# A change to a kernel

A Trainium2 kernel in Tile for eight cores. Each change is traced through the code before it is run; then its result is given, and at the end why.

## The inputs

From the reference program:

~~~python
D_MODEL = 1024
BATCH = 1
SEQ = 256
DEPTH = 1
RET_HEADS = 8
RET_QK_DIM = 64
RET_V_DIM = 128
RET_CHUNK = 128
ROPE_BASE = 10000.0
MOBA_HEADS = 8
MOBA_HEAD_DIM = 64
MOBA_BLOCK = 256
MOBA_TOPK = 3
MOBA_Q_CHUNK = 32
REL_BUCKETS = 32
REL_MAX_DIST = 2048
PEER_HEADS = 8
PEER_N_KEYS = 128
PEER_N_EXPERTS = PEER_N_KEYS * PEER_N_KEYS
PEER_QUERY_DIM = 256
PEER_TOPK = 16
PEER_TOKEN_CHUNK = 128
NORM_EPS = 1e-6
NEG_INF = -1e30
RET_QK_W = RET_HEADS * RET_QK_DIM
RET_V_W = RET_HEADS * RET_V_DIM
MOBA_W = MOBA_HEADS * MOBA_HEAD_DIM
IN_SIZES = (RET_QK_W, RET_QK_W, RET_V_W, RET_V_W, MOBA_W, MOBA_W, MOBA_W, D_MODEL, D_MODEL)
IN_WIDTH = sum(IN_SIZES)
kernel_name = "hybrid_retention_moba_peer_layer"
_drawn_inputs = setup_float32
def setup_float32(seed: int = 0) -> dict:
    key = jax.random.key(0)
    ks = jax.random.split(key, 14)
    f32 = jnp.float32
    nrm = lambda k, shape, scale: jax.random.normal(k, shape, f32) * scale
    return {
        "x": nrm(ks[0], (BATCH, SEQ, D_MODEL), 1.0),
        "mix_norm_g": 1.0 + nrm(ks[1], (DEPTH, D_MODEL), 0.1),
        "w_in": nrm(ks[2], (DEPTH, D_MODEL, IN_WIDTH), D_MODEL ** -0.5),
        "ret_w_branch": nrm(ks[3], (DEPTH, RET_V_W, D_MODEL), RET_V_W ** -0.5),
        "moba_q_gain": 1.0 + nrm(ks[4], (DEPTH, MOBA_HEAD_DIM), 0.1),
        "moba_k_gain": 1.0 + nrm(ks[5], (DEPTH, MOBA_HEAD_DIM), 0.1),
        "moba_w_branch": nrm(ks[6], (DEPTH, MOBA_W, D_MODEL), MOBA_W ** -0.5),
        "rel_bias": nrm(ks[7], (REL_BUCKETS, MOBA_HEADS), 0.5),
        "w_out": nrm(ks[8], (DEPTH, D_MODEL, D_MODEL), D_MODEL ** -0.5),
        "ffn_norm_g": 1.0 + nrm(ks[9], (DEPTH, D_MODEL), 0.1),
        "peer_w_q": nrm(ks[10], (DEPTH, D_MODEL, PEER_HEADS * PEER_QUERY_DIM), D_MODEL ** -0.5),
        "peer_sub_keys": nrm(ks[11], (DEPTH, PEER_HEADS, 2, PEER_N_KEYS, PEER_QUERY_DIM // 2), (PEER_QUERY_DIM // 2) ** -0.5),
        "peer_u": nrm(ks[12], (DEPTH, PEER_N_EXPERTS, D_MODEL), D_MODEL ** -0.5),
        "peer_v": nrm(ks[13], (DEPTH, PEER_N_EXPERTS, D_MODEL), D_MODEL ** -0.5),
    }
def setup_float32(seed=0):
    import zlib
    import numpy as np
    out = dict(_drawn_inputs(seed))
    spreads = {}
    factors = {'moba_q_gain': 6.11,
     'moba_k_gain': 5.314,
     'ffn_norm_g': 8.0,
     'peer_w_q': 3.923,
     'peer_sub_keys': 3.931,
     'peer_u': 4.33,
     'peer_v': 3.913}
    for name, (base, spread) in spreads.items():
        noise = np.random.default_rng([zlib.crc32(name.encode()), seed]).standard_normal(out[name].shape)
        drawn = base * np.exp(spread * noise) if base else spread * noise
        out[name] = __import__('jax').numpy.asarray(drawn.astype(out[name].dtype))
    for name, factor in factors.items():
        out[name] = (out[name] * factor).astype(out[name].dtype)
    return out
def setup_inputs():
    return {k: jnp.asarray(v).astype(jnp.bfloat16) for k, v in setup_float32(0).items()}
~~~

## The kernel

This version passes the check below.

~~~python
import math
import numpy as np
import ml_dtypes
import concourse.bass as bass
import concourse.tile as tile
from concourse import mybir
DT = mybir.dt
BF, F16, F32, U32, I32 = DT.bfloat16, DT.float16, DT.float32, DT.uint32, DT.int32
AF = mybir.ActivationFunctionType
OP = mybir.AluOpType
AX = mybir.AxisListType
ALL = ("core_a", "core_b", "hbm")
GROUPS = [list(range(8))]
EPS = 1e-6
NEG = -1e30
def input_shard_spec():
    return {
        "ret_w_branch": (None, None, ALL),
        "moba_w_branch": (None, None, ALL),
        "rel_bias": (None, ALL),
        "w_out": (None, None, ALL),
        "peer_w_q": (None, None, ALL),
        "peer_sub_keys": (None, ALL, None, None, None),
        "peer_u": (None, ALL, None),
        "peer_v": (None, ALL, None),
    }
def _tables():
    bf = ml_dtypes.bfloat16
    half = 32
    inv = np.float32(10000.0) ** (-np.arange(half, dtype=np.float32) / np.float32(half))
    ang = np.arange(256, dtype=np.float32)[:, None] * inv[None, :].astype(np.float32)
    c, s = np.cos(ang), np.sin(ang)
    rope = np.stack([np.concatenate([c, c], 1), np.concatenate([-s, s], 1)], 1)
    rope = rope.reshape(2, 128, 2, 64).transpose(1, 0, 2, 3)
    lg = np.log1p(-np.exp2(-5.0 - np.arange(8, dtype=np.float64)))
    rel = np.arange(256)[None, :] - np.arange(256)[:, None]
    dec = np.where(rel >= 0, np.exp(np.maximum(rel, 0)[None] * lg[:, None, None]), 0.0)
    dec = np.concatenate([dec[:, :128, :], dec[:, 128:, 128:]], 2) / 8
    n = np.arange(256)
    nf = np.maximum(n, 1).astype(np.float32)
    large = 16 + (np.log(nf / np.float32(16)) / np.float32(math.log(2048 / 16)) * np.float32(16)).astype(np.int32)
    bucket = np.where(n < 16, n, np.minimum(large, 31))
    oh = np.zeros((33, 384), np.float32)
    for m in range(384):
        if m <= 255:
            oh[bucket[255 - m], m] = 1
        else:
            oh[32, m] = 1
    eye = np.eye(128, dtype=np.float32)
    return dict(
        rope=np.ascontiguousarray(rope.astype(np.float16)),
        dec=dec.astype(np.float16),
        oh=oh.astype(bf),
        eye32=eye,
        eyes=np.stack([eye, eye[::-1]], 1).astype(bf),
        esel=np.concatenate([np.concatenate([np.zeros((128, 128 * c)), eye, np.zeros((128, 896 - 128 * c))], 1) for c in range(8)], 1).astype(bf),
        io16=np.tile(np.arange(128, dtype=np.float32), (128, 1)).astype(np.float16),
        iof=np.tile(np.arange(16, dtype=np.float32), (128, 1)),
    )
def kernel(tc, ins, outs):
    nc = tc.nc
    out = outs[0]
    tab = {k: nc.inline_tensor(v, name="tab_" + k) for k, v in _tables().items()}
    pid = nc.partition_id()
    ET = mybir.EngineType
    with (
        tc.sbuf_pool(name="big", bufs=1) as big,
        tc.sbuf_pool(name="wk", bufs=2) as wk,
        tc.sbuf_pool(name="ub", bufs=4) as ub,
        tc.psum_pool(name="tp", bufs=2) as tp,
        tc.psum_pool(name="mm", bufs=4) as mm,
        tc.psum_pool(name="pa", bufs=2) as pa,
        tc.tile_pool(name="dr", bufs=1, space=bass.MemoryType.DRAM) as dr,
        tc.manual_schedule(engines={ET.PE, ET.DVE, ET.Activation, ET.SP}),
    ):
        v, a, g, pe = nc.vector, nc.scalar, nc.gpsimd, nc.tensor
        def B(name, shape, dtype, tag=None):
            return big.tile(shape, dtype, name=name, tag=tag or name)
        def MM(name, shape=(128, 512), dtype=F32):
            return mm.tile(list(shape), dtype, name=name, tag="mm")
        def TP(name, shape, dtype):
            return tp.tile(list(shape), dtype, name=name, tag="tp")
        wz = B("wz", [128, 128], BF)
        v.memset(wz[:], 0.0)
        def warm(n):
            pwz = pa.tile([128, 512], F32, name="pwz", tag="pa")
            for _ in range(n):
                pe.matmul(pwz[:, 0:128], wz[:], wz[:], start=True, stop=True)
        warm(24)
        wrm = B("wrm", [128, 2], F32)
        v.memset(wrm[:], 0.0)
        a.activation(wrm[:, 1:2], wrm[:, 0:1], AF.Exp)
        x_sb = B("x_sb", [128, 2, 1024], BF)
        xv = ins["x"][0].rearrange("(a p) d -> p a d", p=128)
        eyes = B("eyes", [128, 2, 128], BF)
        oh = B("oh", [33, 384], BF)
        grow = B("grow", [11, 128], BF)
        v.memset(grow[:], 0.0)
        rb = B("rb", [33, 1], BF)
        v.memset(rb[32:33, :], NEG)
        nc.sync.dma_start(x_sb[:, 0, :], xv[:, 0, :])
        a.dma_start(eyes[:], tab["eyes"][:])
        a.dma_start(grow[0:8, :], ins["mix_norm_g"][0].rearrange("(k p) -> k p", p=128))
        nc.sync.dma_start(x_sb[:, 1, :], xv[:, 1, :])
        g.dma_start(rb[0:32, :], ins["rel_bias"][:])
        a.dma_start(oh[:], tab["oh"][:])
        g.dma_start(grow[8:9, :], ins["ffn_norm_g"][:, bass.ds(pid * 128, 128)])
        g.dma_start(grow[9:10, 0:64], ins["moba_q_gain"][:])
        g.dma_start(grow[10:11, 0:64], ins["moba_k_gain"][:])
        w_in = ins["w_in"][0].rearrange("(k p) n -> p k n", p=128)
        w_sb = B("w_sb", [128, 8, 832], BF, "t16")
        segs = [(3072, 64, 0), (3584, 64, 64), (0, 64, 128), (512, 64, 192), (4096, 64, 256),
                (1024, 128, 320), (2048, 128, 448), (4608, 128, 576), (5632, 128, 704)]
        def load_w(lo, hi):
            for src, wd, dst in segs[lo:hi]:
                nc.sync.dma_start(w_sb[:, :, dst:dst + wd], w_in[:, :, bass.ds(pid * wd + src, wd)])
        load_w(0, 2)
        w16 = B("w16", [1, 384], BF)
        wdram = dr.tile([1, 384], BF, name="wdram")
        hank = B("hank", [128, 256], BF)
        eye32 = B("eye32", [128, 128], F32)
        rope = B("rope", [128, 2, 2, 64], F16)
        dec = B("dec", [128, 384], F16)
        xo = B("xo", [128, 2, 128], BF)
        wr = B("wr", [128, 8, 128], BF)
        wm = B("wm", [128, 4, 128], BF)
        keys = B("keys", [128, 2, 128], BF)
        wq = B("wq", [128, 8, 256], BF)
        wo = B("wo", [128, 8, 128], BF)
        iof = B("iof", [128, 16], F32)
        io16 = B("io16", [128, 128], F16)
        iot = B("iot", [128, 128, 16], F16)
        u_in = ins["peer_u"][0].rearrange("(j p) d -> p j d", p=128)
        u_sb = {}
        v_sb = B("v_sb", [128, 16, 1024], BF)
        v_in = ins["peer_v"][0].rearrange("(j p) d -> p j d", p=128)
        gscr = dr.tile([1, 64], F16, name="gscr")
        ngate = [0]
        def gate(ap):
            n = ngate[0]
            ngate[0] += 1
            nc.sync.dma_start(gscr[0:1, 2 * n:2 * n + 2], ap)
        QCH = (0, 1, 2, 6, 7)
        u_q = ins["peer_u"][0].rearrange("(c e j) (q x) -> c q j e x", c=8, j=32, q=4)
        def load_u(c):
            ut = ub.tile([128, 2, 1024], BF, name="u_sb")
            if c in QCH:
                for q in range(4):
                    nc.sync.dma_start(ut[q * 32:(q + 1) * 32].rearrange("p t (e x) -> p (t e) x", e=4), u_q[c, q])
            else:
                nc.sync.dma_start(ut[:], u_in[:, 2 * c:2 * c + 2, :])
            u_sb[c] = ut
        ident, anti = eyes[:, 0, :], eyes[:, 1, :]
        id16 = B("id16", [128, 128], F16)
        g.tensor_copy(id16[:], ident)
        ones32 = B("ones32", [128, 128], F32)
        g.memset(ones32[:], 1.0)
        ones16 = B("ones16", [128, 128], F16)
        g.memset(ones16[:], 1.0)
        onesb = B("onesb", [128, 1], BF)
        g.memset(onesb[:], 1.0)
        nhalf = B("nhalf", [128, 4], F32)
        g.memset(nhalf[:], -0.5)
        def prsqrt(ap, add):
            v.tensor_scalar(ap, ap, add, None, OP.add)
            g.tensor_tensor(ap, ap, nhalf[:, 0:2], OP.pow)
        ss = B("ss", [128, 2], F32)
        rstd = B("rstd", [128, 2], F32)
        rsh = B("rsh", [128, 2], F32)
        e2 = B("e2", [128, 2], F32)
        def xsq(t):
            junk = wk.tile([128, 1024], BF, name="junk", bufs=1)
            a.activation(junk[:], x_sb[:, t, :], AF.Square, scale=1.0 / 32, accum_out=ss[:, t:t + 1])
        xsq(0)
        xsq(1)
        g.tensor_scalar(rstd[:], ss[:], EPS, None, OP.add)
        g.tensor_tensor(rstd[:], rstd[:], nhalf[:, 0:2], OP.pow)
        xgs = [B("xg%d" % t, [128, 8, 128], F32, "xg%d" % t) for t in range(2)]
        xh = B("xh", [128, 8, 256], F16, "t4a")
        xl = B("xl", [128, 8, 256], F16, "t4b")
        pts = []
        pg = MM("pg", (128, 16), BF)
        gT = B("gT", [128, 16], F32)
        gT2 = B("gT2", [128, 16], F32)
        pe.transpose(pg[:, 0:8], grow[0:8, :], ident[0:8, 0:8])
        v.tensor_copy(gT[:, 0:8], pg[:, 0:8])
        for t in range(2):
            pt = TP("pt", [128, 8, 128], BF)
            for k in range(8):
                pe.transpose(pt[:, k, :], x_sb[:, t, k * 128:(k + 1) * 128], ident)
            pts.append(pt)
        pw = MM("pw")
        pe.matmul(pw[0:1, 0:384], rb[:], oh[:], start=True, stop=True)
        warm(10)
        for t in range(2):
            v.tensor_tensor(xgs[t][:], pts[t][:], gT[:, 0:8, None].to_broadcast([128, 8, 128]), OP.mult)
            a.copy(xh[:, :, t * 128:(t + 1) * 128], xgs[t][:])
        a.copy(w16[:], pw[0:1, 0:384])
        nc.sync.dma_start(eye32[:], tab["eye32"][:])
        load_w(2, 4)
        nc.sync.dma_start(rope[:], tab["rope"][:])
        load_w(4, 6)
        nc.sync.dma_start(wdram[:], w16[:])
        nc.sync.dma_start(dec[:], tab["dec"][bass.ds(pid, 1)].rearrange("a p n -> p (a n)"))
        load_w(6, 7)
        hs_ = wdram[:]
        nc.sync.dma_start(hank[:], bass.AP(tensor=hs_.tensor, offset=hs_.offset, ap=[[1, 128], [1, 256]]))
        load_w(7, 9)
        nc.sync.dma_start(xo[:], xv[:, :, bass.ds(pid * 128, 128)])
        nc.sync.dma_start(wr[:], ins["ret_w_branch"][0].rearrange("(p k) n -> p k n", k=8))
        nc.sync.dma_start(wm[:], ins["moba_w_branch"][0].rearrange("(p k) n -> p k n", k=4))
        nc.sync.dma_start(keys[:], ins["peer_sub_keys"][0, 0].rearrange("c n d -> n c d"))
        nc.sync.dma_start(wq[:], ins["peer_w_q"][0].rearrange("(k p) n -> p k n", p=128))
        nc.sync.dma_start(wo[:], ins["w_out"][0].rearrange("(p k) n -> p k n", k=8))
        nc.sync.dma_start(io16[:], tab["io16"][:])
        nc.sync.dma_start(iof[:], tab["iof"][:])
        v.tensor_tensor(xl[:, :, 0:128], xgs[0][:], xh[:, :, 0:128], OP.subtract)
        v.tensor_scalar(e2[:], ss[:], EPS, EPS, OP.add, OP.mult)
        v.tensor_scalar(rsh[:], rstd[:], 0.5, None, OP.mult)
        v.tensor_tensor(xl[:, :, 128:256], xgs[1][:], xh[:, :, 128:256], OP.subtract)
        ts_ = [slice(t * 128, (t + 1) * 128) for t in range(2)]
        vv = B("vv", [128, 2, 192], F16)
        qkn = B("qkn", [128, 2, 128], F32)
        hq = [B("hq%d" % t, [128, 2], F32) for t in range(2)]
        rqk = B("rqk", [128, 2, 128], F16)
        psA = [MM("psA%d" % t) for t in range(2)]
        psBq = MM("psBq", (128, 2, 128))
        psBv = MM("psBv", (128, 2, 192))
        psBg = pa.tile([128, 2, 128], F32, name="psBg", tag="pa")
        def amm(t, src, start):
            for k in range(8):
                pe.matmul(psA[t][:, 0:128], src[:, k, ts_[t]], w_sb[:, k, 0:128], start=(start and k == 0), stop=(not start and k == 7))
        def bmm(ps, t, lo, hi):
            for k in range(8):
                pe.matmul(ps[:, t, :], xh[:, k, ts_[t]], w_sb[:, k, lo:hi], start=(k == 0), stop=(k == 7))
        diag = B("diag", [128, 2, 128], F32)
        gk = B("gk", [64, 1], F32)
        amm(0, xh, True)
        bmm(psBq, 0, 128, 256)
        a.activation(rqk[:, 0, :], psBq[:, 0, :], AF.Copy, scale=rstd[:, 0:1])
        amm(1, xh, True)
        pg2 = TP("pg2", (128, 16), BF)
        pe.transpose(pg2[:, 0:11], grow[:], ident[0:11, 0:11])
        v.tensor_copy(gT2[:, 0:11], pg2[:, 0:11])
        v.scalar_tensor_tensor(gk[:], gT2[0:64, 9:10], 0.125, gT2[0:64, 10:11], OP.mult, OP.mult)
        amm(0, xl, False)
        bmm(psBq, 1, 128, 256)
        def sqs(t):
            junk2 = wk.tile([128, 2, 64], F32, name="junk2")
            for c in range(2):
                a.activation(junk2[:, c, :], psA[t][:, c * 64:(c + 1) * 64], AF.Square, scale=0.125, accum_out=hq[t][:, c:c + 1])
        def hqp(t):
            v.tensor_scalar(hq[t][:], hq[t][:], e2[:, t:t + 1], None, OP.add)
            g.tensor_tensor(hq[t][:], hq[t][:], nhalf[:, 0:2], OP.pow)
        def qnorm(t):
            v.tensor_tensor(qkn[:, t, :].rearrange("p (c d) -> p c d", c=2),
                            psA[t][:, 0:128].rearrange("p (c d) -> p c d", c=2),
                            hq[t][:, :, None].to_broadcast([128, 2, 64]), OP.mult)
        m1 = B("m1", [128, 2, 2, 64], F32)
        m2 = B("m2", [128, 2, 2, 64], F32)
        rqk16 = B("rqk16", [128, 2, 2, 64], F16)
        def rotary(t, part):
            r3 = rqk[:, t, :].rearrange("p (c d) -> p c d", c=2)
            if part:
                v.tensor_tensor(rqk16[:, t], m1[:, t], m2[:, t], OP.add)
                return
            v.tensor_tensor(m1[:, t], r3, rope[:, t, 0:1, :].to_broadcast([128, 2, 64]), OP.mult)
            for h in range(2):
                o_, i_ = slice(h * 32, h * 32 + 32), slice(32 - h * 32, 64 - h * 32)
                v.tensor_tensor(m2[:, t, :, o_], r3[:, :, i_], rope[:, t, 1:2, o_].to_broadcast([128, 2, 32]), OP.mult)
        rotary(0, 0)
        sqs(0)
        a.activation(rqk[:, 1, :], psBq[:, 1, :], AF.Copy, scale=rstd[:, 1:2])
        amm(1, xl, False)
        rotary(0, 1)
        hqp(0)
        sqs(1)
        qT = B("qT", [64, 256], F32)
        kT = B("kT", [64, 256], F32)
        rT = B("rT", [64, 2, 256], F16)
        prt = TP("prt", [128, 2, 256], F16)
        pq = [TP("pqk0", [128, 256], F32), MM("pqk1", (128, 256))]
        def qkT(t, part):
            if part == 0:
                for c in range(2):
                    pe.transpose(pq[c][0:64, ts_[t]], qkn[:, t, c * 64:(c + 1) * 64], eye32[:])
                a.copy(qT[:, ts_[t]], pq[0][0:64, ts_[t]])
            else:
                v.tensor_scalar(kT[:, ts_[t]], pq[1][0:64, ts_[t]], gk[:], None, OP.mult)
        def rtT(t):
            for c in range(2):
                pe.transpose(prt[0:64, c, ts_[t]], rqk16[:, t, c, :], id16[:])
            a.copy(rT[:, :, ts_[t]], prt[0:64, :, ts_[t]])
        rtT(0)
        bmm(psBv, 0, 256, 448)
        rotary(1, 0)
        hqp(1)
        qnorm(0)
        rotary(1, 1)
        warm(4)
        a.activation(vv[:, 0, :], psBv[:, 0, :], AF.Copy, scale=rstd[:, 0:1])
        qkT(0, 0)
        rtT(1)
        bmm(psBv, 1, 256, 448)
        qnorm(1)
        qkT(0, 1)
        qkT(1, 0)
        qkT(1, 1)
        psr = pa.tile([128, 512], F32, name="psr", tag="pa")
        rs16 = B("rs16", [128, 384], F16)
        pe.matmul(psr[:, 0:256], rT[:, 1, 0:128], rT[:, 0, :], start=True, stop=True)
        pe.matmul(psr[:, 256:384], rT[:, 1, 128:256], rT[:, 0, 128:256], start=True, stop=True)
        a.activation(vv[:, 1, :], psBv[:, 1, :], AF.Copy, scale=rstd[:, 1:2])
        psS = [MM("psS%d" % t) for t in range(2)]
        def logits(t):
            n = 128 * (t + 1)
            pe.matmul(psS[t][:, 0:n], qT[:, t * 128:(t + 1) * 128], kT[:, 0:n], start=True, stop=False)
            pe.matmul(psS[t][:, 0:n], anti, hank[:, 256 - n:256], start=False, stop=True)
        nms = [wk.tile([128, 1], F32, name="nm") for _ in range(2)]
        zs = [wk.tile([128, 1], F32, name="z") for _ in range(2)]
        p32s = [wk.tile([128, 256], F32, name="p32") for _ in range(2)]
        p16s = [wk.tile([128, 256], F16, name="p16") for _ in range(2)]
        def smax(t):
            v.tensor_reduce(nms[t][:], psS[t][:, 0:128 * (t + 1)], AX.X, OP.max, negate=True)
        def sexp(t):
            n = 128 * (t + 1)
            a.activation(p32s[t][:, 0:n], psS[t][:, 0:n], AF.Exp, bias=nms[t][:], accum_out=zs[t][:])
        def snorm(t):
            n = 128 * (t + 1)
            v.reciprocal(zs[t][:], zs[t][:])
            v.tensor_scalar(p16s[t][:, 0:n], p32s[t][:, 0:n], zs[t][:], None, OP.mult)
        logits(0)
        v.tensor_tensor(rs16[:], psr[:, 0:384], dec[:], OP.mult)
        smax(0)
        sexp(0)
        logits(1)
        smax(1)
        sexp(1)
        pso = psr[:, 0:256].rearrange("p (t c) -> p t c", t=2)
        pe.matmul(pso[:, 0, :], rs16[:, 0:128], vv[:, 0, 64:192], start=True, stop=True)
        pe.matmul(pso[:, 1, :], rs16[:, 128:256], vv[:, 0, 64:192], start=True, stop=False)
        pe.matmul(pso[:, 1, :], rs16[:, 256:384], vv[:, 1, 64:192], start=False, stop=True)
        bmm(psBg, 0, 448, 576)
        bmm(psBg, 1, 448, 576)
        psG = [MM("psG%d" % c) for c in range(2)]
        def gates(c):
            for k in range(8):
                pe.matmul(psG[c][:, 0:256], w_sb[:, k, 576 + c * 128:704 + c * 128], xh[:, k, :], start=(k == 0), stop=(k == 7))
        gates(0)
        mvar = B("mvar", [128, 2, 2], F32)
        for t in range(2):
            st = wk.tile([128, 6], F32, name="st")
            v.bn_stats(st[:], pso[:, t, :])
            v.bn_aggr(mvar[:, t, :], st[:])
        prsqrt(mvar[:, :, 1], EPS)
        snorm(0)
        snorm(1)
        th = B("th", [128, 2, 128], F32)
        s1 = B("s1", [128, 2, 128], F32)
        for t in range(2):
            a.activation(th[:, t, :], psBg[:, t, :], AF.Tanh, scale=rsh[:, t:t + 1])
        for t in range(2):
            a.activation(diag[:, t, :], eye32[:], AF.Copy, scale=rstd[:, t:t + 1])
        pT = B("pT", [128, 3, 128], F16)
        ptp = TP("ptp", [128, 3, 128], F16)
        for t in range(2):
            for j in range(t + 1):
                pe.transpose(ptp[:, t + j, :], p16s[t][:, j * 128:(j + 1) * 128], id16[:])
        for t in range(2):
            v.scalar_tensor_tensor(s1[:, t, :], th[:, t, :], 1.0, psBg[:, t, :], OP.add, OP.mult)
        v.tensor_copy(pT[:], ptp[:])
        po = MM("po")
        pe.matmul(po[0:64, 0:128], vv[:, 0, 0:64], pT[:, 0, :], start=True, stop=True)
        pe.matmul(po[0:64, 128:256], vv[:, 0, 0:64], pT[:, 1, :], start=True, stop=False)
        pe.matmul(po[0:64, 128:256], vv[:, 1, 0:64], pT[:, 2, :], start=False, stop=True)
        atT = B("atT", [64, 256], F16)
        a.copy(atT[:], po[0:64, 0:256])
        grT = B("grT", [128, 256], F16)
        pgr = TP("pgr", [128, 2, 128], F16)
        gr = B("gr", [128, 2, 128], F16)
        on = B("on", [128, 2, 128], F32)
        for t in range(2):
            v.scalar_tensor_tensor(on[:, t, :], pso[:, t, :], mvar[:, t, 0:1], s1[:, t, :], OP.subtract, OP.mult)
        for t in range(2):
            v.tensor_scalar(gr[:, t, :], on[:, t, :], mvar[:, t, 1:2], rsh[:, t:t + 1], OP.mult, OP.mult)
            pe.transpose(pgr[:, t, :], gr[:, t, :], id16[:])
        v.tensor_copy(grT[:], pgr[:].rearrange("p a b -> p (a b)"))
        gate(grT[0:1, 0:2])
        load_u(0)
        load_u(1)
        prb = TP("prb", [128, 256], F32)
        for t in range(2):
            pe.matmul(prb[:, t * 128:(t + 1) * 128], ones32[:], diag[:, t, :], start=True, stop=True)
        rbc = B("rbc", [128, 256], F32)
        a.copy(rbc[:], prb[:])
        gates(1)
        gath_r = B("gath_r", [128, 8, 256], F16, "t4c")
        gath_a = B("gath_a", [128, 4, 256], F16, "t4d")
        with tc.collective(replica_groups=GROUPS, shared_outs=[gath_a[:], gath_r[:]], sems=2, stream="e1") as cc:
            cc.remote_dma_broadcast_einops(gath_a[:], atT[:], remote_sem=cc.sems[0], repeat="R (m k) f -> S (R m) k f", sizes=dict(k=4))
            cc.remote_dma_broadcast_einops(gath_r[:], grT[:], remote_sem=cc.sems[1], repeat="R (m k) f -> S (R m) k f", sizes=dict(k=8))
            cc.wait_inc(cc.sems[0], 16, acquire=[gath_a[:]])
            cc.wait_inc(cc.sems[1], 16, acquire=[gath_r[:]])
        tg = B("tg", [128, 2, 256], F32)
        for c in range(2):
            v.tensor_tensor(tg[:, c, :], psG[c][:, 0:256], rbc[:], OP.mult)
            a.activation(tg[:, c, :], tg[:, c, :], AF.Tanh, scale=0.5)
        xoT = B("xoT", [128, 256], F32)
        xog = B("xog", [128, 256], F32)
        gho = B("gho", [128, 1], F32)
        pxo = TP("pxo", [128, 256], BF)
        for t in range(2):
            pe.transpose(pxo[:, t * 128:(t + 1) * 128], xo[:, t, :], ident)
        a.copy(xoT[:], pxo[:])
        a.activation(xog[:], pxo[:], AF.Copy, scale=gT2[:, 8:9])
        a.activation(wrm[:, 1:2], wrm[:, 0:1], AF.Gelu)
        v.tensor_scalar(gho[:], gT2[:, 8:9], 0.5, None, OP.mult)
        uT = B("uT", [128, 4, 2048], F32)
        uTb = uT[:].bitcast(BF).rearrange("p q (e s) -> p q s e", s=2)
        def utrans(j, eng):
            ptu = TP("ptu", [128, 4, 128], F32)
            for q in range(4):
                pe.transpose(ptu[:, q, :], u_sb[j // 2][:, j % 2, :].bitcast(F32).rearrange("p (m y) -> p y m", y=4)[:, q], eye32[:])
            (v.tensor_copy if eng is v else a.copy)(uT[:, :, j * 128:(j + 1) * 128], ptu[:])
        def utq(j):
            v.transpose(uT[:, :, j * 128:(j + 1) * 128].rearrange("p b (e j) -> p e b j", e=4),
                        u_sb[j // 2][:, j % 2, :].bitcast(F32).rearrange("p (e i b) -> p e b i", e=4, b=4))
        keysT = B("keysT", [128, 2, 128], BF)
        wqT = B("wqT", [128, 2, 1024], BF)
        wqk = B("wqk", [128, 8, 256], F16)
        ptk = TP("ptk", [128, 2, 128], BF)
        for c in range(2):
            pe.transpose(ptk[:, c, :], keys[:, c, :], ident)
        v.tensor_copy(keysT[:], ptk[:])
        psz = MM("psz")
        psy = [MM("psy%d" % t, (128, 128)) for t in range(2)]
        for r in range(4):
            pe.matmul(psz[:, 0:256], wm[:, r, :], gath_a[:, r, :], start=(r == 0), stop=(r == 3))
        for t in range(2):
            for r in range(8):
                pe.matmul(psy[t][:], wr[:, r, :], gath_r[:, r, ts_[t]], start=(r == 0), stop=(r == 7))
        mb_ = B("mb_", [128, 256], F32)
        ma_ = B("ma_", [128, 256], F32)
        m16 = B("m16", [128, 256], F16)
        v.scalar_tensor_tensor(mb_[:], tg[:, 1, :], 1.0, psz[:, 0:256], OP.add, OP.mult)
        for t in range(2):
            v.scalar_tensor_tensor(ma_[:, ts_[t]], tg[:, 0, ts_[t]], 1.0, psy[t][:], OP.add, OP.mult)
            v.tensor_tensor(m16[:, ts_[t]], ma_[:, ts_[t]], mb_[:, ts_[t]], OP.add)
        gath_m = B("gath_m", [128, 8, 256], F16, "t4a")
        with tc.collective(replica_groups=GROUPS, shared_outs=[gath_m[:]], sems=1, stream="e2") as cc:
            cc.remote_dma_broadcast_einops(gath_m[:], m16[:], remote_sem=cc.sems[0], repeat="R (m k) f -> S (R m) k f", sizes=dict(k=8))
            cc.wait_inc(cc.sems[0], 16, acquire=[gath_m[:]])
        gate(m16[0:1, 0:2])
        load_u(2)
        def wqkp(k2):
            ps = MM("pwk", (128, 2, 256))
            for kk in range(2):
                for c in range(2):
                    k = k2 * 2 + kk
                    pe.matmul(ps[:, kk, c * 128:(c + 1) * 128], wqT[:, c, :].rearrange("p (m x) -> p x m", x=8)[:, k], keysT[:, c, :],
                              start=True, stop=True)
            a.copy(wqk[:, k2 * 2:k2 * 2 + 2, :], ps[:])
        for c in range(2):
            ptq = TP("ptq", [128, 8, 128], BF)
            for k in range(8):
                pe.transpose(ptq[:, k, :], wq[:, k, c * 128:(c + 1) * 128], ident)
            (v.tensor_copy if c else a.copy)(wqT[:, c, :], ptq[:].rearrange("p k d -> p (k d)"))
        wqkp(0)
        wqkp(1)
        for j in range(0, 4):
            utq(j)
        warm(12)
        px = [MM("px%d" % t, (128, 128)) for t in range(2)]
        for t in range(2):
            for r in range(8):
                pe.matmul(px[t][:], wo[:, r, :], gath_m[:, r, ts_[t]], start=(r == 0), stop=(r == 7))
        warm(16)
        x2 = B("x2", [128, 256], F32)
        x2h = B("x2h", [128, 256], F16)
        sq = B("sq", [128, 256], BF)
        pay = B("pay", [128, 256], F16)
        pss_ = B("pss_", [128, 2], F32)
        for t in range(2):
            v.scalar_tensor_tensor(pay[:, ts_[t]], px[t][:], gho[:], xog[:, ts_[t]], OP.mult, OP.add)
        for t in range(2):
            v.scalar_tensor_tensor(x2[:, ts_[t]], px[t][:], 0.5, xoT[:, ts_[t]], OP.mult, OP.add)
        a.activation(sq[:], x2[:], AF.Square, scale=1.0 / 32)
        pss2 = MM("pss2", (128, 2))
        for t in range(2):
            pe.matmul(pss2[:, t:t + 1], sq[:, t * 128:(t + 1) * 128], onesb[:], start=True, stop=True)
        v.tensor_scalar(pss_[:], pss2[:], EPS / 8, None, OP.add)
        gx = B("gx", [128, 8, 256], F16, "t4b")
        gxf = gx[:]
        gss = B("gss", [128, 8, 2], F32)
        with tc.collective(replica_groups=GROUPS, shared_outs=[gx[:], gss[:]], sems=2, stream="e2b") as cc:
            cc.remote_dma_broadcast_einops(gx[:], pay[:], remote_sem=cc.sems[0], repeat="R (k x) f -> S (R k) x f", sizes=dict(x=8))
            cc.remote_dma_broadcast_einops(gss[:], pss_[:], remote_sem=cc.sems[1], repeat="R p f -> S p R f")
            cc.wait_inc(cc.sems[0], 16, acquire=[gx[:]])
            cc.wait_inc(cc.sems[1], 16, acquire=[gss[:]])
        wqkp(2)
        wqkp(3)
        gate(pss_[0:1, 0:1].bitcast(F16))
        for c in range(3, 8):
            load_u(c)
        esel = B("esel", [128, 1024], BF)
        nc.sync.dma_start(esel[:], tab["esel"][:, bass.ds(pid * 1024, 1024)])
        a.copy(x2h[:], x2[:])
        for j in range(4, 6):
            utq(j)
        warm(6)
        r2 = B("r2", [128, 2], F32)
        v.tensor_reduce(r2[:], gss[:].rearrange("p r t -> p t r"), AX.X, OP.add)
        g.tensor_tensor(r2[:], r2[:], nhalf[:, 0:2], OP.pow)
        psc = [pa.tile([128, 512], F32, name="psc%d" % t, tag="pa") for t in range(2)]
        def scores(t):
            for k in range(8):
                pe.matmul(psc[t][:, 0:256], gxf[:, k, t * 128:(t + 1) * 128], wqk[:, k, :], start=(k == 0), stop=(k == 7))
        scores(0)
        diag2 = B("diag2", [128, 2, 128], F16, "diag")
        for t in range(2):
            v.tensor_scalar(diag2[:, t, :], id16[:], r2[:, t:t + 1], None, OP.mult)
        prb2 = TP("prb2", [128, 256], F32)
        for t in range(2):
            pe.matmul(prb2[:, t * 128:(t + 1) * 128], ones16[:], diag2[:, t, :], start=True, stop=True)
        r2bc = B("r2bc", [128, 256], F16)
        a.copy(r2bc[:], prb2[:])
        h2 = B("h2", [128, 8, 256], F16, "t4c")
        scores(1)
        utrans(6, a)
        idxT = [B("idxT%d" % t, [16, 8, 3, 16], F16) for t in range(2)]
        idx = [B("idx%d" % t, [128, 3, 16], F16) for t in range(2)]
        tk = [dict() for _ in range(2)]
        def topk_a(t):
            ps = psc[t]
            top = wk.tile([128, 2, 16], F32, name="top")
            tix = wk.tile([128, 2, 16], U32, name="tix")
            tif = wk.tile([128, 2, 16], F32, name="tif")
            srs = [wk.tile([128, 128], F32, name="sr%d" % c) for c in range(2)]
            sc = [ps[:, c * 128:(c + 1) * 128] for c in range(2)]
            for c in range(2):
                v.max(top[:, c, 0:8], sc[c])
            if t == 0:
                for k in range(0, 8, 2):
                    v.tensor_tensor(h2[:, k:k + 2, :], gxf[:, k:k + 2, :], r2bc[:, None, :].to_broadcast([128, 2, 256]), OP.mult)
            for c in range(2):
                v.match_replace(srs[c][:], top[:, c, 0:8], sc[c], -3e38)
            for c in range(2):
                v.max(top[:, c, 8:16], srs[c][:])
            cand = wk.tile([128, 112], F32, name="cand")
            v.tensor_tensor(cand[:, 0:64].rearrange("p (a b) -> p a b", b=16), top[:, 0, 0:4, None].to_broadcast([128, 4, 16]),
                            top[:, 1, None, :].to_broadcast([128, 4, 16]), OP.add)
            v.tensor_tensor(cand[:, 64:112].rearrange("p (a b) -> p a b", b=4), top[:, 0, 4:16, None].to_broadcast([128, 12, 4]),
                            top[:, 1, None, 0:4].to_broadcast([128, 12, 4]), OP.add)
            for c in range(2):
                v.max_index(tix[:, c, 0:8], top[:, c, 0:8], sc[c])
                v.max_index(tix[:, c, 8:16], top[:, c, 8:16], srs[c][:])
            v.tensor_copy(tif[:], tix[:])
            tk[t].update(tif=tif, cand=cand)
        def topk_m(t):
            cand = tk[t]["cand"]
            cf = cand[:]
            cr = wk.tile([128, 112], F32, name="cr")
            fin = wk.tile([128, 16], F32, name="fin")
            pos = wk.tile([128, 16], U32, name="pos")
            dlt = wk.tile([128, 16], F32, name="dlt")
            th2 = wk.tile([128, 16], F32, name="th2")
            rsc = wk.tile([128, 1], F32, name="rsc")
            v.max(fin[:, 0:8], cf)
            v.tensor_scalar(rsc[:], r2[:, t:t + 1], 0.5, None, OP.mult)
            v.match_replace(cr[:], fin[:, 0:8], cf, -3e38)
            v.max_index(pos[:, 0:8], fin[:, 0:8], cf)
            v.max(fin[:, 8:16], cr[:])
            v.tensor_scalar(dlt[:], fin[:], fin[:, 0:1], None, OP.subtract)
            v.max_index(pos[:, 8:16], fin[:, 8:16], cr[:])
            tk[t].update(pos=pos, th2=th2, dlt=dlt, rsc=rsc)
        def topk_b(t):
            tif, pos, th2 = (tk[t][n] for n in ("tif", "pos", "th2"))
            pk = wk.tile([128, 3, 16], F32, name="pk")
            ab = wk.tile([128, 2, 16], U32, name="ab")
            abf = wk.tile([128, 2, 16], F32, name="abf")
            z = wk.tile([128, 1], F32, name="z2")
            ex = wk.tile([128, 16], F32, name="ex")
            eq = [wk.tile([128, 16, 16], F32, name="eq") for _ in range(2)]
            v.tensor_scalar(ab[:, 0, :], pos[:], 4, None, OP.logical_shift_right)
            v.tensor_scalar(ab[:, 1, :], pos[:], 2, None, OP.logical_shift_right)
            v.tensor_scalar(ex[:], th2[:], -1.0, 1.0, OP.mult, OP.add)
            v.scalar_tensor_tensor(abf[:, 0, :], ab[:, 1, :], -12.0, ab[:, 0, :], OP.add, OP.max)
            v.reciprocal(ex[:], ex[:])
            v.tensor_scalar(abf[:, 1, :], abf[:, 0, :], -4.0, -48.0, OP.mult, OP.add)
            v.scalar_tensor_tensor(abf[:, 1, :], abf[:, 0, :], -16.0, abf[:, 1, :], OP.mult, OP.max)
            v.tensor_tensor(abf[:, 1, :], abf[:, 1, :], pos[:], OP.add)
            for c in range(2):
                v.tensor_tensor(eq[c][:], abf[:, c, :, None].to_broadcast([128, 16, 16]),
                                iof[:, None, :].to_broadcast([128, 16, 16]), OP.is_equal)
            v.scalar_tensor_tensor(ex[:], th2[:], 1.0, ex[:], OP.add, OP.mult, accum_out=z[:])
            for c in range(2):
                v.tensor_tensor(eq[c][:], eq[c][:], tif[:, c, None, :].to_broadcast([128, 16, 16]), OP.mult)
            v.reciprocal(z[:], z[:])
            v.tensor_reduce(pk[:, 0, :], eq[0][:], AX.X, OP.add)
            v.tensor_scalar(pk[:, 2, :], ex[:], z[:], None, OP.mult)
            v.tensor_reduce(pk[:, 1, :], eq[1][:], AX.X, OP.add)
            tk[t]["pk"] = pk
        def topk_t(t):
            a.activation(tk[t]["th2"][:], tk[t]["dlt"][:], AF.Tanh, scale=tk[t]["rsc"][:])
        def topk_c(t):
            pti = TP("pti", (128, 512), F32)
            for q in range(3):
                pe.transpose(pti[0:16, q * 128:(q + 1) * 128], tk[t]["pk"][:, q, :], eye32[:])
            a.copy(idxT[t][:].rearrange("k s q t -> k q s t"),
                   pti[0:16, 0:384].rearrange("k (q s t) -> k q s t", q=3, s=8))
            with tc.collective(replica_groups=GROUPS, shared_outs=[idx[t][:].rearrange("p q t -> p (q t)")], sems=1, stream="e3%d" % t) as cc:
                cc.remote_dma_broadcast_einops(idx[t][:].rearrange("p q t -> p (q t)"), idxT[t][:].rearrange("k s q t -> k (s q t)"),
                                               remote_sem=cc.sems[0], rearrange="R k (S f) -> S (R k) f")
                cc.wait_inc(cc.sems[0], 16, acquire=[idx[t][:].rearrange("p q t -> p (q t)")])
        AT = B("AT", [128, 16, 256], F16, "t16")
        def uphase(j0, j1):
            for j in range(j0, j1):
                ps = MM("psu")
                for k in range(8):
                    pe.matmul(ps[:, 0:256], uTb[:, k // 2, k % 2, j * 128:(j + 1) * 128], h2[:, k, :], start=(k == 0), stop=(k == 7))
                a.activation(AT[:, j, :], ps[:, 0:256], AF.Gelu)
        P1 = [B("P1%d" % t, [128, 128, 16], F16, "xg%d" % t) for t in range(2)]
        P2 = [B("P2%d" % t, [128, 128, 16], F16, ("x_sb", "wqT")[t]) for t in range(2)]
        gs = [B("gs%d" % t, [128, 8, 16, 16], F16, ("t4d", "t4a")[t]) for t in range(2)]
        grx = [B("grx%d" % t, [128, 8, 16, 16], F16, ("wq", "grx1")[t]) for t in range(2)]
        HT = [B("HT%d" % t, [128, 16, 128], F16, ("t4b", "t4d")[t]) for t in range(2)]
        def onehot(t, q):
            sl = slice(q * 8, q * 8 + 8)
            ib = [idx[t][:, n, None, sl].to_broadcast([128, 128, 8]) for n in range(3)]
            v.tensor_tensor(P1[t][:, :, sl], iot[:, :, sl], ib[0], OP.is_equal)
            v.tensor_tensor(P2[t][:, :, sl], iot[:, :, sl], ib[1], OP.is_equal)
            v.tensor_tensor(P1[t][:, :, sl], P1[t][:, :, sl], ib[2], OP.mult)
        def gphase(t, q):
            gv = gs[t][:].rearrange("p c j t -> p t (c j)")
            ps = MM("psg", (128, 4, 128))
            for i in range(4):
                pe.matmul(ps[:, i, :], P2[t][:, :, q * 4 + i], P1[t][:, :, q * 4 + i], start=True, stop=True)
            a.copy(gv[:, q * 4:q * 4 + 4, :], ps[:])
        def exch4(t):
            o_, i_ = [q[t][:].rearrange("p c j t -> p c (j t)") for q in (grx, gs)]
            with tc.collective(replica_groups=GROUPS, shared_outs=[o_], sems=1, stream="e4%d" % t) as cc:
                cc.remote_dma_broadcast_einops(o_, i_, remote_sem=cc.sems[0], rearrange="R p S f -> S p R f")
                cc.wait_inc(cc.sems[0], 16, acquire=[o_])
        def hphase(t, j0=0, j1=16):
            for j in range(j0, j1, 4):
                v.tensor_tensor(HT[t][:, j:j + 4, :].rearrange("p j (r t) -> p j r t", r=8),
                                AT[:, j:j + 4, t * 128:(t + 1) * 128].rearrange("p j (r t) -> p j r t", r=8),
                                grx[t][:, :, j:j + 4, :].rearrange("p r j t -> p j r t"), OP.mult)
        accs = {}
        pieces = {(t, h): (h * 512, 512, 0) for t in range(2) for h in range(2)}
        pieces[1, 1] = (512, 448, 0)
        pieces[1, 2] = (960, 64, 1)
        def vmm(t, h, j0, j1):
            lo, w, _ = pieces[t, h]
            if j0 == 0:
                accs[t, h] = pa.tile([128, 512], F32, name="ac", tag="pa")
                pe.matmul(accs[t, h][:, 0:w], x2h[:, t * 128:(t + 1) * 128], esel[:, lo:lo + w], start=True, stop=False)
            for j in range(j0, j1):
                pe.matmul(accs[t, h][:, 0:w], HT[t][:, j, :], v_sb[:, j, lo:lo + w], start=False, stop=(j == 15))
        def vout(t, h):
            lo, w, direct = pieces[t, h]
            part = wk.tile([128, 512], BF, name="part")
            a.copy(part[:, 0:w], accs[t, h][:, 0:w])
            if direct:
                ri = B("rid", [128, 8, w], BF, "wr")[:]
            else:
                ri = wk.tile([128, 512], BF, name="ri")[:, 0:w].rearrange("p (r c) -> p r c", r=8)
            with tc.collective(replica_groups=GROUPS, shared_outs=[ri], sems=1, stream="e5%d%d" % (t, h)) as cc:
                if direct:
                    cc.remote_dma_broadcast_einops(ri, part[:, 0:w], remote_sem=cc.sems[0], repeat="R p c -> S p R c")
                else:
                    cc.remote_dma_broadcast_einops(ri, part[:, 0:w], remote_sem=cc.sems[0], rearrange="R p (S c) -> S p R c")
                cc.wait_inc(cc.sems[0], 16, acquire=[ri])
            accs[t, h] = ri
        def tail(t, h):
            lo, w, direct = pieces[t, h]
            ri = accs[t, h]
            c = w if direct else w // 8
            ps = MM("prd", (128, c))
            for r in range(8):
                pe.matmul(ps[:], ident, ri[:, r, :], start=(r == 0), stop=(r == 7))
            red = wk.tile([128, 128], BF, name="red")
            v.tensor_copy(red[:, 0:c], ps[:])
            if direct:
                nc.sync.dma_start(out[0, t * 128:(t + 1) * 128, lo:lo + w], red[:, 0:c])
                return
            fo = wk.tile([128, 512], BF, name="fo")[:, 0:w].rearrange("p (r c) -> p r c", r=8)
            with tc.collective(replica_groups=GROUPS, shared_outs=[fo], sems=1, stream="e6%d%d" % (t, h)) as cc:
                cc.remote_dma_broadcast_einops(fo, red[:, 0:c], remote_sem=cc.sems[0], repeat="R p c -> S p R c")
                cc.wait_inc(cc.sems[0], 16, acquire=[fo])
            nc.sync.dma_start(out[0, t * 128:(t + 1) * 128, lo:lo + w], fo.rearrange("p r c -> p (r c)"))
        topk_a(0)
        topk_m(0)
        def uu(j, tr=True, io=True):
            uphase(j, j + 1)
            if tr:
                uextra(j)
        def uextra(j):
            if j + 7 < 12:
                utrans(j + 7, a)
            if j < 4:
                a.copy(iot[:, j * 32:(j + 1) * 32, :], io16[:, j * 32:(j + 1) * 32, None].to_broadcast([128, 32, 16]))
        def load_v(c):
            nc.sync.dma_start(v_sb[:, 2 * c:2 * c + 2, :], v_in[:, 2 * c:2 * c + 2, :])
        load_v(0)
        load_v(1)
        uu(0)
        uphase(1, 2)
        topk_t(0)
        uextra(1)
        topk_b(0)
        uu(2)
        uu(3)
        uphase(4, 5)
        topk_c(0)
        uextra(4)
        gate(idx[0][0:1, 0, 0:2])
        for c in range(2, 5):
            load_v(c)
        topk_a(1)
        for j in range(5, 8):
            uu(j)
        for q in range(2):
            onehot(0, q)
        gphase(0, 0)
        gphase(0, 1)
        for j in range(12, 16):
            utq(j)
        topk_m(1)
        uu(8)
        uu(9)
        topk_t(1)
        gphase(0, 2)
        gphase(0, 3)
        exch4(0)
        gate(gs[0][0:1, 7, 15, 14:16])
        load_v(5)
        topk_b(1)
        for j in range(10, 13):
            uu(j)
        topk_c(1)
        gate(idxT[1][0:1, 7, 2, 0:2])
        load_v(6)
        load_v(7)
        hphase(0, 0, 12)
        for j in range(13, 16):
            uu(j)
        onehot(1, 0)
        hphase(0, 12, 16)
        onehot(1, 1)
        vmm(0, 0, 0, 9)
        gphase(1, 0)
        gphase(1, 1)
        vmm(0, 0, 9, 16)
        gphase(1, 2)
        gphase(1, 3)
        vout(0, 0)
        exch4(1)
        vmm(0, 1, 0, 16)
        vout(0, 1)
        hphase(1)
        tail(0, 0)
        vmm(1, 0, 0, 16)
        vout(1, 0)
        tail(0, 1)
        vmm(1, 1, 0, 16)
        vout(1, 1)
        tail(1, 0)
        vmm(1, 2, 0, 16)
        vout(1, 2)
        tail(1, 1)
        tail(1, 2)
~~~

## The check

Each version is built for the chip and then run in the instruction-level simulator with its race detector on. The run must end, and the outputs must be finite and agree with the reference within bounds. A version can fail by a data race, a semaphore race, a deadlock, NaN or inf, wrong values, a read of memory that it has not written, or a refusal by the build. The simulator fills memory that was never written with NaN and refuses most reads of bytes that still belong to an earlier tile. Tile gives a tile its slot at its first write; tiles of one tag take their slots in the order in which the code first writes them, while other ready work may be reordered; a deadlock over slots is found when the kernel is built.

## Change 1, to the kernel above

~~~diff
--- before.py
+++ after.py
@@ -129,7 +129,6 @@
         wo = B("wo", [128, 8, 128], BF)
         iof = B("iof", [128, 16], F32)
         io16 = B("io16", [128, 128], F16)
-        iot = B("iot", [128, 128, 16], F16)
         u_in = ins["peer_u"][0].rearrange("(j p) d -> p j d", p=128)
         u_sb = {}
         v_sb = B("v_sb", [128, 16, 1024], BF)
@@ -140,16 +139,18 @@
             n = ngate[0]
             ngate[0] += 1
             nc.sync.dma_start(gscr[0:1, 2 * n:2 * n + 2], ap)
-        QCH = (0, 1, 2, 6, 7)
+        QCH = (0, 1, 2, 7)
         u_q = ins["peer_u"][0].rearrange("(c e j) (q x) -> c q j e x", c=8, j=32, q=4)
-        def load_u(c):
-            ut = ub.tile([128, 2, 1024], BF, name="u_sb")
+        def load_u(c, lo=0, hi=4):
+            if c not in u_sb:
+                u_sb[c] = ub.tile([128, 2, 1024], BF, name="u_sb")
+            ut = u_sb[c]
             if c in QCH:
-                for q in range(4):
+                for q in range(lo, hi):
                     nc.sync.dma_start(ut[q * 32:(q + 1) * 32].rearrange("p t (e x) -> p (t e) x", e=4), u_q[c, q])
             else:
-                nc.sync.dma_start(ut[:], u_in[:, 2 * c:2 * c + 2, :])
-            u_sb[c] = ut
+                for h in range(lo // 2, hi // 2):
+                    nc.sync.dma_start(ut[:, h, :], u_in[:, 2 * c + h, :])
         ident, anti = eyes[:, 0, :], eyes[:, 1, :]
         id16 = B("id16", [128, 128], F16)
         g.tensor_copy(id16[:], ident)
@@ -157,6 +158,8 @@
         g.memset(ones32[:], 1.0)
         ones16 = B("ones16", [128, 128], F16)
         g.memset(ones16[:], 1.0)
+        x2f = B("x2f", [128, 2, 1024], F16)
+        g.memset(x2f[:], 0.0)
         onesb = B("onesb", [128, 1], BF)
         g.memset(onesb[:], 1.0)
         nhalf = B("nhalf", [128, 4], F32)
@@ -214,6 +217,7 @@
         nc.sync.dma_start(wo[:], ins["w_out"][0].rearrange("(p k) n -> p k n", k=8))
         nc.sync.dma_start(io16[:], tab["io16"][:])
         nc.sync.dma_start(iof[:], tab["iof"][:])
+        load_u(0, 0, 3)
         v.tensor_tensor(xl[:, :, 0:128], xgs[0][:], xh[:, :, 0:128], OP.subtract)
         v.tensor_scalar(e2[:], ss[:], EPS, EPS, OP.add, OP.mult)
         v.tensor_scalar(rsh[:], rstd[:], 0.5, None, OP.mult)
@@ -452,6 +456,7 @@
             cc.wait_inc(cc.sems[0], 16, acquire=[gath_m[:]])
         gate(m16[0:1, 0:2])
         load_u(2)
+        load_u(3, 0, 2)
         def wqkp(k2):
             ps = MM("pwk", (128, 2, 256))
             for kk in range(2):
@@ -499,12 +504,15 @@
             cc.wait_inc(cc.sems[1], 16, acquire=[gss[:]])
         wqkp(2)
         wqkp(3)
-        gate(pss_[0:1, 0:1].bitcast(F16))
-        for c in range(3, 8):
+        gate(pay[0:1, 254:256])
+        load_u(3, 2, 4)
+        for c in range(4, 8):
             load_u(c)
-        esel = B("esel", [128, 1024], BF)
-        nc.sync.dma_start(esel[:], tab["esel"][:, bass.ds(pid * 1024, 1024)])
         a.copy(x2h[:], x2[:])
+        pxr = MM("pxr", (128, 2, 128))
+        for t in range(2):
+            pe.matmul(pxr[:, t, :], x2h[:, ts_[t]], id16[:], start=True, stop=True)
+        a.copy(x2f[:, :, bass.ds(pid * 128, 128)], pxr[:])
         for j in range(4, 6):
             utq(j)
         warm(6)
@@ -527,8 +535,9 @@
         h2 = B("h2", [128, 8, 256], F16, "t4c")
         scores(1)
         utrans(6, a)
-        idxT = [B("idxT%d" % t, [16, 8, 3, 16], F16) for t in range(2)]
-        idx = [B("idx%d" % t, [128, 3, 16], F16) for t in range(2)]
+        utrans(7, a)
+        idxT = [B("idxT%d" % t, [16, 8, 3, 16], F32) for t in range(2)]
+        idx = [B("idx%d" % t, [128, 3, 16], F32) for t in range(2)]
         tk = [dict() for _ in range(2)]
         def topk_a(t):
             ps = psc[t]
@@ -619,22 +628,20 @@
                 for k in range(8):
                     pe.matmul(ps[:, 0:256], uTb[:, k // 2, k % 2, j * 128:(j + 1) * 128], h2[:, k, :], start=(k == 0), stop=(k == 7))
                 a.activation(AT[:, j, :], ps[:, 0:256], AF.Gelu)
-        P1 = [B("P1%d" % t, [128, 128, 16], F16, "xg%d" % t) for t in range(2)]
-        P2 = [B("P2%d" % t, [128, 128, 16], F16, ("x_sb", "wqT")[t]) for t in range(2)]
+        P1 = [B("P1%d" % t, [128, 16, 128], F16, "xg%d" % t) for t in range(2)]
+        P2 = [B("P2%d" % t, [128, 16, 128], F16, ("x_sb", "wqT")[t]) for t in range(2)]
         gs = [B("gs%d" % t, [128, 8, 16, 16], F16, ("t4d", "t4a")[t]) for t in range(2)]
         grx = [B("grx%d" % t, [128, 8, 16, 16], F16, ("wq", "grx1")[t]) for t in range(2)]
         HT = [B("HT%d" % t, [128, 16, 128], F16, ("t4b", "t4d")[t]) for t in range(2)]
         def onehot(t, q):
-            sl = slice(q * 8, q * 8 + 8)
-            ib = [idx[t][:, n, None, sl].to_broadcast([128, 128, 8]) for n in range(3)]
-            v.tensor_tensor(P1[t][:, :, sl], iot[:, :, sl], ib[0], OP.is_equal)
-            v.tensor_tensor(P2[t][:, :, sl], iot[:, :, sl], ib[1], OP.is_equal)
-            v.tensor_tensor(P1[t][:, :, sl], P1[t][:, :, sl], ib[2], OP.mult)
+            for i in range(q * 4, q * 4 + 4):
+                v.tensor_scalar(P2[t][:, i, :], io16[:], idx[t][:, 1, i:i + 1], None, OP.is_equal)
+                v.tensor_scalar(P1[t][:, i, :], io16[:], idx[t][:, 0, i:i + 1], idx[t][:, 2, i:i + 1], OP.is_equal, OP.mult)
         def gphase(t, q):
             gv = gs[t][:].rearrange("p c j t -> p t (c j)")
             ps = MM("psg", (128, 4, 128))
             for i in range(4):
-                pe.matmul(ps[:, i, :], P2[t][:, :, q * 4 + i], P1[t][:, :, q * 4 + i], start=True, stop=True)
+                pe.matmul(ps[:, i, :], P2[t][:, q * 4 + i, :], P1[t][:, q * 4 + i, :], start=True, stop=True)
             a.copy(gv[:, q * 4:q * 4 + 4, :], ps[:])
         def exch4(t):
             o_, i_ = [q[t][:].rearrange("p c j t -> p c (j t)") for q in (grx, gs)]
@@ -648,19 +655,18 @@
                                 grx[t][:, :, j:j + 4, :].rearrange("p r j t -> p j r t"), OP.mult)
         accs = {}
         pieces = {(t, h): (h * 512, 512, 0) for t in range(2) for h in range(2)}
-        pieces[1, 1] = (512, 448, 0)
-        pieces[1, 2] = (960, 64, 1)
+        pieces[1, 1] = (512, 384, 0)
+        pieces[1, 2] = (896, 128, 1)
         def vmm(t, h, j0, j1):
             lo, w, _ = pieces[t, h]
             if j0 == 0:
                 accs[t, h] = pa.tile([128, 512], F32, name="ac", tag="pa")
-                pe.matmul(accs[t, h][:, 0:w], x2h[:, t * 128:(t + 1) * 128], esel[:, lo:lo + w], start=True, stop=False)
             for j in range(j0, j1):
-                pe.matmul(accs[t, h][:, 0:w], HT[t][:, j, :], v_sb[:, j, lo:lo + w], start=False, stop=(j == 15))
+                pe.matmul(accs[t, h][:, 0:w], HT[t][:, j, :], v_sb[:, j, lo:lo + w], start=(j == 0), stop=(j == 15))
         def vout(t, h):
             lo, w, direct = pieces[t, h]
             part = wk.tile([128, 512], BF, name="part")
-            a.copy(part[:, 0:w], accs[t, h][:, 0:w])
+            v.tensor_tensor(part[:, 0:w], accs[t, h][:, 0:w], x2f[:, t, lo:lo + w], OP.add)
             if direct:
                 ri = B("rid", [128, 8, w], BF, "wr")[:]
             else:
@@ -691,15 +697,10 @@
             nc.sync.dma_start(out[0, t * 128:(t + 1) * 128, lo:lo + w], fo.rearrange("p r c -> p (r c)"))
         topk_a(0)
         topk_m(0)
-        def uu(j, tr=True, io=True):
+        def uu(j):
             uphase(j, j + 1)
-            if tr:
-                uextra(j)
-        def uextra(j):
-            if j + 7 < 12:
-                utrans(j + 7, a)
-            if j < 4:
-                a.copy(iot[:, j * 32:(j + 1) * 32, :], io16[:, j * 32:(j + 1) * 32, None].to_broadcast([128, 32, 16]))
+            if j + 8 < 14:
+                utrans(j + 8, a)
         def load_v(c):
             nc.sync.dma_start(v_sb[:, 2 * c:2 * c + 2, :], v_in[:, 2 * c:2 * c + 2, :])
         load_v(0)
@@ -707,47 +708,47 @@
         uu(0)
         uphase(1, 2)
         topk_t(0)
-        uextra(1)
+        utrans(9, a)
         topk_b(0)
         uu(2)
         uu(3)
         uphase(4, 5)
         topk_c(0)
-        uextra(4)
-        gate(idx[0][0:1, 0, 0:2])
+        utrans(12, a)
+        gate(idx[0][0:1, 0, 0:1].bitcast(F16))
         for c in range(2, 5):
             load_v(c)
         topk_a(1)
-        for j in range(5, 8):
+        for j in range(5, 9):
             uu(j)
-        for q in range(2):
+        for q in range(4):
             onehot(0, q)
+        topk_m(1)
+        uu(9)
+        topk_t(1)
+        utq(14)
+        utq(15)
+        topk_b(1)
         gphase(0, 0)
         gphase(0, 1)
-        for j in range(12, 16):
-            utq(j)
-        topk_m(1)
-        uu(8)
-        uu(9)
-        topk_t(1)
+        uu(10)
         gphase(0, 2)
         gphase(0, 3)
         exch4(0)
         gate(gs[0][0:1, 7, 15, 14:16])
         load_v(5)
-        topk_b(1)
-        for j in range(10, 13):
-            uu(j)
+        uu(11)
+        uu(12)
         topk_c(1)
-        gate(idxT[1][0:1, 7, 2, 0:2])
+        gate(idxT[1][0:1, 7, 2, 0:1].bitcast(F16))
         load_v(6)
         load_v(7)
         hphase(0, 0, 12)
         for j in range(13, 16):
             uu(j)
-        onehot(1, 0)
         hphase(0, 12, 16)
-        onehot(1, 1)
+        for q in range(4):
+            onehot(1, q)
         vmm(0, 0, 0, 9)
         gphase(1, 0)
         gphase(1, 1)
@@ -757,8 +758,8 @@
         vout(0, 0)
         exch4(1)
         vmm(0, 1, 0, 16)
+        hphase(1)
         vout(0, 1)
-        hphase(1)
         tail(0, 0)
         vmm(1, 0, 0, 16)
         vout(1, 0)
~~~

### Trace

1. The diff, in order.
 - `iot` is dropped (4096 B per partition).
 - `QCH` loses 6. `load_u` gains `lo, hi` and keeps its tile in `u_sb`; non-QCH chunks load in two halves.
 - `x2f` [128,2,1024] F16 is added, with a Pool memset.
 - `load_u(0, 0, 3)` comes early, and `load_u(3, 0, 2)` follows `load_u(2)`.
 - A gate moves from `pss_` to `pay`; then `load_u(3, 2, 4)` and chunks 4 to 7.
 - `esel` is dropped. `pxr` (tag mm), two matmuls and a dynamic ScalarE copy into `x2f` come in.
 - `utrans(7, a)` moves up. `idxT` and `idx` become F32. `P1` and `P2` become [128,16,128], and `onehot` uses `tensor_scalar`.
 - Pieces become 384 and 128 wide. `vmm` loses the esel matmul, and `vout` adds `x2f` on VectorE.
 - The utrans, utq, onehot, gphase and topk calls are reordered; `hphase(1)` precedes `vout(0, 1)`.

2. Layout against transposer: does each chunk's load match its transposer? QCH is 0, 1, 2, 7, so row blocks j = 0..5 and 14, 15 need `utq`. Those calls are `range(0, 4)`, `range(4, 6)`, `utq(14)` and `utq(15)`. The `utrans` calls are 6, 7, then 8 from `uu(0)`, 9 explicit, 10 and 11 from `uu(2)` and `uu(3)`, 12 explicit, and 13 from `uu(5)`. `uu(6)` gives 14 < 14, which is false. All 16 blocks are covered once, in the matching layout, and each precedes its `uphase(j)`: block 8 is made at j=0, and 14 and 15 come after `uu(9)`.

3. The split loads. `load_u(3, 0, 2)` runs h in range(0,1) and writes `ut[:, 0, :]` from `u_in[:, 6, :]`. `load_u(3, 2, 4)` runs range(1,2) and writes half 1 from row 7. Default arguments give h = 0, 1.
 Chunk 0: the early call writes q = 0, 1, 2, and the retained `load_u(0)` writes q = 0..3 into the same tile. Three quarters are written twice with equal bytes. Can that race? The Trainium skill's DMA page says that two DMAs on one queue are not ordered in completion, so queue order alone would not do. Both name the same Tile tile, however, so the WAW is recorded and gets a semaphore, and `utq(0)` follows the last write. It is redundant only.

4. Slots of `ub`, 4 buffers. First writes go 0, 1, 2, 3, then 4 (after utq 0, 1), 5 (after utq 2, 3), 6 (after utq 4, 5) and 7 (after utrans 6, 7). SP is in program order, so could it block something that these need? `utq(4)` and `utq(5)` need only chunk 2, loaded before the pay gate. `utrans(6)` and `utrans(7)` need chunk 3, whose second half precedes chunk 4 on SP. PE reaches them after `scores(1)`, which needs the gx exchange and nothing later on SP. `load_v(0)` follows chunk 7. No cycle.

5. `pxr`. `x2h[:, ts_[t]]` is [d 128, tok 128] F16 and `id16` is F16, so the output is [tok, d]. It takes 256 fp32 columns, 1 KiB of one bank. Both matmuls start=True on disjoint columns, and neither accumulates afterwards, so clearing bits loses nothing. Tag mm has 4 slots: px0, px1, pss2, pwk2, pwk3, pxr. `pxr` needs px1 free, and its last readers `pay` and `x2` are earlier on DVE. ACT then runs `a.copy(x2h)`, PE the matmuls, ACT the copy out: a chain without a loop.

6. `a.copy(x2f[:, :, bass.ds(pid * 128, 128)], pxr[:])`. Who writes the other columns? `g.memset(x2f[:], 0.0)` covers all 1024 for both t. Output and input are [128,2,128]; the largest offset is 896+128 = 1024, in bounds. Partition dim 0 is whole, and the register offset lies in the free dimension; the F16 address is a multiple of 2. Is `pid` usable on ScalarE? The passing kernel uses it on SP and Pool DMAs; an ACT use is new, and no printed line limits `nc.partition_id()` to those engines. A small doubt remains over the build. Memset, copy and `vout` read are all on one tile, hence ordered.

7. Value of the residual. The old esel block of core c was the identity at columns 128c..128c+127, so the accumulator received x2h there. Now the same F16 values, exact through an identity product, are added in `vout` before the BF rounding. `vmm` has `start=(j == 0)`, and `vmm(0, 0, 9, 16)` continues with start=False in its own bank; the gphase matmuls between use mm banks. Each group thus begins with cleared bits. `vout` has one PSUM operand and one SBUF operand on VectorE, which is legal.

8. One-hots. `io16` is [128,128] with column value k. The scalars are `[P,1]` F32, and the two pointer scalars share F32, as the Trainium skill's VectorE page requires. P1 = (k == idx0) * weight, P2 = (k == idx1), the same formula as before. Indices up to 127 are exact. `onehot(t, q)` writes i = 4q..4q+3: q=0 gives 0..3, q=3 gives 12..15. `gphase` reads `q * 4 + i`, and all four one-hot calls precede it. `P2[t][:, i, :]` is a contiguous 128-column operand. Each tile is 4096 B, equal to the tags xg0 and xg1 (8*128*4), x_sb and wqT.

9. F32 indices. `idxT` viewed as [16, 384] splits into S=8, f=48; `idx` is [128,48]. Both ends and the transposed copy from `pti` are F32. Gates: `[0:1, 0, 0:1].bitcast(F16)` is (1,2), fitting `gscr`; six gates reach column 12 of 64. `pay[0:1, 254:256]` is F16 (1,2), written by the t=1 half before the gate.

10. Pieces. (1,1) is 512..895 with c = 48; (1,2) is 896..1023, direct, `rid` 8*128*2 = 2048 B, equal to `wr`. `red` holds 128 columns. The union covers 1024.

11. Order on DVE and the rest. `onehot(0, 0..3)` waits for `idx[0]`, produced after `topk_c(0)`, earlier on PE and ACT. `topk_m(1)` follows, then `topk_t(1)` on ACT after `uu(9)`, whose Gelu needs nothing from it. `topk_b(1)` precedes `topk_c(1)`.
 Could `hphase(1)` before `vout(0, 1)` hang? It waits for exch4(1), which needs `gs[1]` from gphase(1) on PE and ACT; PE runs those before `vmm(0, 1)`. The DVE work exch4(1) needs (`onehot(1)`) is earlier, and `vout(0, 0)` is already issued. No core's exch4(1) needs `vout(0, 1)`. Tag pa: ac(1,0) waits for `vout(0, 0)`, ac(1,1) for `vout(0, 1)`, both earlier on DVE than anything that needs them. HT1 takes t4d after gs0, whose readers exch4(0) and the gate are long past.

12. Space: -4096 - 2048 + 4096 + 1536 + 192 = -320 B per partition before padding. No growth.

13. Weighing. No fault was found. The riskiest new access is the ScalarE write to `x2f` at a pid offset; it is closed by the full memset on the same tile and the 1024 bound, with only register availability on ACT unproved. Next comes the double load of chunk 0, closed by the shared tile. The forecast is that the version passes.

Verdict before the run: it passes the check (chance of passing: 83 in 100).

### Result

The version produced NaN or inf.

~~~text
concourse.bass_interp.WorkerFailure: Worker process crashed during simulation: 7 (exit code 1)
Worker 7 raised bass_rust.NonfiniteError: idxT1_803 has 1 nan elements, 50%
~~~

## Trying a fix

The message says that on worker 7 a read of `idxT1` found 1 NaN among its elements, 50%, so the read covered two. The read of two elements is `gate(idxT[1][0:1, 7, 2, 0:1].bitcast(F16))`. Change 1 made `idxT` F32 and cut one F32 word into two F16 halves. Plane 2 comes from `pk[:, 2, :]`, the softmax weight, whose low mantissa bits are arbitrary: when bits 10 to 14 are all ones and a lower one is set, the low half is an F16 NaN. The word itself is finite. The gate needs a word of the same `a.copy` whose halves are always finite. Plane 1 holds a key index, an integer from 0 to 127: low half zero, high half at most 0x42FE. The gate on `idx[0]` already reads plane 0, equally an index, and stays.

~~~diff
--- before.py
+++ after.py
@@ -741,5 +741,5 @@
         uu(12)
         topk_c(1)
-        gate(idxT[1][0:1, 7, 2, 0:1].bitcast(F16))
+        gate(idxT[1][0:1, 7, 1, 0:1].bitcast(F16))
         load_v(6)
         load_v(7)
~~~

One `a.copy` writes all three planes of `idxT[1]`, so the gate still holds `load_v(6)` and `load_v(7)` to the same point. Its word is now an exact small integer, finite in both F16 halves. Shape, count and space do not change. What remains is a fault hidden behind this stop: the F32 one-hots for t=1, the residual added in `vout` and the 128-wide direct piece. Their bounds and orders hold on reading, so passing is likely. Chance of passing: 88 in 100.

The patched version passed the check.

The run confirms that no operand met in it was NaN or inf and that the rest of change 1 passes; the patched version was not run on a chip. The patch only quiets the check: the gate no longer copies bits that spell an F16 NaN into the unread `gscr`, and everything that reaches the output is computed as before. The gate still waits for the same `a.copy`, so no order is added and no part of the change given up. Both `.bitcast(F16)` gates remain, and they pass the check as long as both halves of the word that they read are finite in F16, as with an index from 0 to 127.

## Why change 1 failed

The deciding rule is that an operand is tested for NaN in the dtype it is read as. The message counts two elements for one F32 word, and the patched run bears the rule out: the broadcast there still reads the same weight as F32, and nothing is reported. Before the change `idxT` was F16, so the gate on plane 2 read true F16 weights.

On a chip only the checker objects: the gate is a plain F16 to F16 copy, the weight is unharmed, and nothing printed reads `gscr`.

The trace in hindsight. Step 9 went wrong. It says of the gates "`[0:1, 0, 0:1].bitcast(F16)` is (1,2), fitting `gscr`", checking shape and column count only. Which value the second gate takes was not asked: `idxT[1][0:1, 7, 2, 0:1]` selects a full-precision quotient, whereas the `idx[0]` gate selects an integer. Splitting that F32 word would have shown a free low half, roughly a 1 in 32 risk of NaN per core and about 1 in 5 over eight cores if those bits are evenly spread; the actual bits could not be read from the code.

The passing kernel's `pss_` gate also used `.bitcast(F16)` on F32 and was spared only by its data. Step 13's "No fault was found" falls with step 9, and so does its ranking of the `x2f` write as the riskiest new access. The recount of steps 2, 5 and 12 holds.

To carry over. When an F32 element is read through `.bitcast(F16)`, as after a buffer changes from F16 to F32, ask which value the element holds and whether either 16-bit half can spell a NaN or inf, not only whether the shape fits.
